# A change to a kernel

A Trainium2 kernel in raw Bass for eight cores. Each change is traced through the code before it is run; then its result is given, and at the end why.

## The inputs

From the reference program:

~~~python
D_MODEL = 1024
BATCH = 32
SEQ = 2048
DEPTH = 1
MIX_W = D_MODEL
POOL_W = (3 * D_MODEL) // 8
SSM_W = (3 * D_MODEL) // 8
ATT_W = D_MODEL - POOL_W - SSM_W
IN_W = 2 * MIX_W
POOL_WINDOWS = (2, 4, 8, 16)
POOL_GROUPS = len(POOL_WINDOWS)
POOL_GW = POOL_W // POOL_GROUPS
SSM_GROUP = 16
SSM_NG = SSM_W // SSM_GROUP
SSM_N = 64
DT_MIN = 1e-3
DT_MAX = 1e-1
N_MEM = 256
MEM_HEADS = 4
MEM_HD = ATT_W // MEM_HEADS
EPS = 1e-6
def setup_inputs(seed: int = 0) -> dict:
    key = jax.random.key(seed)
    ks = jax.random.split(key, 20)
    f32 = jnp.float32
    nrm = lambda k, shape, s: jax.random.normal(k, shape, f32) * s
    n_idx = jnp.arange(SSM_N, dtype=f32)
    a_re = -0.5 + nrm(ks[5], (DEPTH, SSM_NG, SSM_N), 1e-2)
    a_im = math.pi * n_idx[None, None, :] + nrm(ks[6], (DEPTH, SSM_NG, SSM_N), 1e-2)
    log_dt = jax.random.uniform(ks[7], (DEPTH, SSM_NG), f32, math.log(DT_MIN), math.log(DT_MAX))
    return {
        "x": nrm(ks[0], (BATCH, SEQ, D_MODEL), 1.0),
        "mem": nrm(ks[1], (BATCH, N_MEM, D_MODEL), 1.0),
        "g_pre": 1.0 + nrm(ks[2], (DEPTH, D_MODEL), 0.02),
        "w_in": nrm(ks[3], (DEPTH, D_MODEL, IN_W), D_MODEL ** -0.5),
        "w_pool": nrm(ks[4], (DEPTH, POOL_GROUPS, POOL_GW, POOL_GW), POOL_GW ** -0.5),
        "pool_scale": 1.0 + nrm(ks[8], (DEPTH, POOL_W), 0.02),
        "a_re": a_re,
        "a_im": a_im,
        "log_dt": log_dt,
        "b_re": nrm(ks[9], (DEPTH, SSM_NG, SSM_N, SSM_GROUP), (2 * SSM_GROUP) ** -0.5),
        "b_im": nrm(ks[10], (DEPTH, SSM_NG, SSM_N, SSM_GROUP), (2 * SSM_GROUP) ** -0.5),
        "c_re": nrm(ks[11], (DEPTH, SSM_NG, SSM_GROUP, SSM_N), (2 * SSM_N) ** -0.5),
        "c_im": nrm(ks[12], (DEPTH, SSM_NG, SSM_GROUP, SSM_N), (2 * SSM_N) ** -0.5),
        "d_skip": nrm(ks[13], (DEPTH, SSM_W), 1.0),
        "w_glu": nrm(ks[14], (DEPTH, SSM_W, 2 * SSM_W), SSM_W ** -0.5),
        "g_mem": 1.0 + nrm(ks[15], (DEPTH, D_MODEL), 0.02),
        "w_kv": nrm(ks[16], (DEPTH, D_MODEL, 2 * ATT_W), D_MODEL ** -0.5),
        "w_out": nrm(ks[17], (DEPTH, MIX_W, D_MODEL), MIX_W ** -0.5),
        "g_post": 1.0 + nrm(ks[18], (DEPTH, D_MODEL), 0.02),
    }
~~~

## The kernel

This version passes the check below. Parts that the changes do not touch are left out, as marked.

~~~python
import contextlib
import math
import numpy as np
import concourse.bass as bass
import concourse.mybir as mybir
from concourse.bass_utils import run_bass_kernel_spmd
F32 = mybir.dt.float32
BF16 = mybir.dt.bfloat16
AF = mybir.ActivationFunctionType
ALU = mybir.AluOpType
N_CORES = 8
D = 1024
# ... lines 13 to 18 left out
T = 1024
# ... lines 20 to 28 left out
    def v(self, dims=None, off=0, p0=0, np_=128):
        if dims is None:
            dims = [[1, self.n]]
        return bass.AP(self.tensor, self.off0 + p0 * self.pstep + off,
                       [[self.pstep, np_]] + [list(d) for d in dims])
class Sig:
    def __init__(self, nc, es, name, keys, unit=1):
        self.sem = es.enter_context(nc.semaphore(name))
        self.pos = {k: (i + 1) * unit for i, k in enumerate(keys)}
    def at(self, *key):
        return self.pos[key]
def build_nc(NB, L):
# ... lines 41 to 65 left out
    with contextlib.ExitStack() as es:
        def raw(name, n, dt):
            return es.enter_context(nc.sbuf_tensor(name, [128, n], dt))
        def sb(name, n, dt):
            return Area(raw(name, n, dt)[:])
        wi = sb("wi", 8 * 2048, BF16)
        wg = sb("wg", 3 * 768, BF16)
        wkv = sb("wkv", 8 * 512, BF16)
        W1 = [sb(f"W1{p}", 12 * 128, BF16) for p in "ri"]
        W3 = [sb(f"W3{p}", 12 * 128, BF16) for p in "ri"]
        Tg = sb("Tg", 24 * 128, BF16)
        cosT = sb("cosT", 12 * 129, F32)
        sinT = sb("sinT", 12 * 129, F32)
# ... lines 79 to 84 stand in the diff
        Vv = sb("Vv", 8 * 128, BF16)
        hT = sb("hT", 8 * 1024, BF16)
        xn = [sb(f"xn{k}", 1024, F32) for k in range(3)]
        hb = [sb(f"hb{k}", 1024, BF16) for k in range(2)]
        Um = sb("Um", 24 * 128, BF16)
        Ug = [sb(f"Ug{k}", 1024, BF16) for k in range(3)]
        Up = sb("Up", 3 * 1056, BF16)
# ... lines 92 to 102 left out
        late = raw("late", 11312, F32)
        lpos = [0]
        def carve(n, dt, reset=False):
# ... lines 106 to 108 left out
            c0 = lpos[0]
# ... lines 110 to 117 left out
        T1 = carve(2 * 4 * 129, F32)
        T2 = carve(516, F32)
        T3 = carve(516, F32)
# ... lines 121 to 123 left out
        sm = {k: carve(12, F32, k == "are") for k in ("are", "aim", "ldt", "dt", "ar", "ai", "c", "s", "t1", "t2",
# ... lines 125 to 131 left out
        tA, tB = Area(tAB.base[:, 0:864]), Area(tAB.base[:, 864:1728])
        Wr, Wi = carve(1536, F32), carve(1536, F32)
        CLr, CLi = carve(1728, F32), carve(1728, F32)
        identf = carve(128, F32)
# ... lines 136 to 138 left out
        Kb = Area(tAB.base.bitcast(BF16))
# ... lines 140 to 143 left out
        ps = es.enter_context(nc.psum_tensor("ps_all", [128, 4096], F32))
        tr = [Area(ps[:, 512 * k:512 * k + 512].bitcast(BF16)) for k in range(2)]
        pS = Area(ps[:, 0:1024])
        pA = Area(ps[:, 1024:2048])
        pB = Area(ps[:, 2048:3072])
        pX = Area(ps[:, 3072:4096])
        def sig(name, keys, unit=1):
            return Sig(nc, es, name, [k if isinstance(k, tuple) else (k,) for k in keys], unit)
        tn = range(N)
# ... lines 153 to 158 left out
        U = range(4)
        small_ld = sig("small_ld", range(5), 16)
        sm_ld = sig("sm_ld", range(3), 16)
        smb_ld = sig("smb_ld", range(4), 16)
        misc_ld = sig("misc_ld", range(4), 16)
        w_ld = [sig(f"w_stage{k}_ld", range(4), 16) for k in range(4)]
# ... lines 165 to 171 stand in the diff
        lam_arai = sig("lam_ar_ai", range(1))
        lam_trig = sig("lam_trig", range(4))
        w_cast = sig("w_cast", range(16))
# ... lines 175 to 179 left out
        Vones = sig("v_ones", range(1))
        wr_ready = sig("wr_ready", range(2))
        wtr = sig("w1_transposed", range(3))
        w1_cp = sig("w1_copied", range(3))
        cl_ready = sig("cl_ready", range(2))
# ... lines 185 to 191 stand in the diff
        fr_sq = sig("front_sq", fronts)
        fr_ms = sig("front_ms", fronts)
        fr_r = sig("front_rstd", fronts)
# ... lines 195 to 211 left out
        wedge = sig("window_edge", [(b, k) for b in range(NB) for k in range(3)])
        pdiff = sig("pool_diff", [(n, k) for n in tn for k in range(3)])
        pool_g = sig("pool_gated", [(n, k) for n in tn for k in range(3)])
# ... lines 215 to 223 stand in the diff
        ytr = sig("y_transposed", [(n, c) for n in tn for c in range(3)])
        yg_cp = sig("yg_copied", [(n, c) for n in tn for c in range(3)])
        glu_mm = sig("glu_matmul", [(n, u) for n in tn for u in range(6)])
        glu_t = sig("glu_tanh", [(n, u) for n in tn for u in range(6)])
        glu_m = sig("glu_mult", [(n, u) for n in tn for u in range(6)])
        ssm_g = sig("ssm_gated", [(n, u) for n in tn for u in range(6)])
        smm = sig("score_matmul", [(n, u, k) for n in tn for u in U for k in range(2)])
        pexp = sig("score_exp", [(n, u, k) for n in tn for u in U for k in range(2)])
# ... lines 232 to 248 left out
        def sync_program(e):
# ... lines 250 to 279 left out
            load(dsk, dskip_d, misc_ld, np_=16)
            load_front(("x", 0, 1))
            load_front(("x", 0, 2))
            for k in ("bre", "bim", "cre", "cim"):
                load(smb[k], sm_d[k], smb_ld)
            for j in range(3, 8):
# ... lines 286 to 299 stand in the diff
                    load_front(f)
                load_residual(n - 1, 0)
# ... lines 302 to 318 left out
        def scalar_program(e):
            def load_w(p):
                hf, dc = divmod(p, 8)
                e.dma_start(out=stage[p % 4].v(), in_=w_in_d[dc * 128:(dc + 1) * 128, hf * 1024:(hf + 1) * 1024]
                            ).then_inc(w_ld[p % 4].sem, 16)
            def cast_w(p):
                hf, dc = divmod(p, 8)
                e.wait_ge(w_ld[p % 4].sem, w_ld[p % 4].at(p // 4))
                m = 640 if hf == 0 else 1024
                e.activation(out=wi.v([[1, m]], off=dc * 2048 + hf * 1024), in_=stage[p % 4].v([[1, m]]), func=AF.Copy,
                             scale=small.v([[1, 1]], off=dc)).then_inc(w_cast.sem, 1)
            def square(front):
                q = fpos[front]
                e.wait_ge(x_ld[q % 3].sem, x_ld[q % 3].at(*front))
                if q > 0:
                    e.wait_ge(fr_sq.sem, fr_sq.at(*fronts[q - 1]))
                if q >= 3:
                    e.wait_ge(fr_h.sem, fr_h.at(*fronts[q - 3]))
                if q == 10:
                    e.wait_ge(kmm.sem, kmm.at(2))
                    e.wait_ge(w3_cp.sem, w3_cp.at(1))
                elif q > 10 and fronts[q - 1][2] == 7:
                    e.wait_ge(o_add.sem, o_add.at(fronts[q - 1][1] - 1, 7))
                unused = yaT if q < 10 else t1b
                e.activation(out=unused.v([[1, 1024]]), in_=xn[q % 3].v(), func=AF.Square,
                             accum_out=st_in.v([[1, 1]], off=4 * (q % 3))).then_inc(fr_sq.sem, 1)
            def hT_copy(n, j):
                e.wait_ge(fr_t.sem, fr_t.at("x", n, j))
                e.activation(out=hT.v([[1024, 8], [1, 128]], off=j * 128), in_=tr[j % 2].v([[128, 8], [1, 128]]),
                             func=AF.Copy).then_inc(hT_cp.sem, 1)
# ... lines 349 to 374 left out
            def den_inverse(n, u):
# ... lines 376 to 378 left out
                e.activation(out=ld.v(np_=64), in_=pX.v([[1, 512]], p0=64, np_=64), func=AF.Ln).then_inc(den.sem, 1)
# ... lines 380 to 391 left out
            def y_gelu(n, c):
# ... lines 393 to 395 left out
                e.activation(out=Um.v([[16, 8], [384, 8], [1, 16]], off=c * 128),
                             in_=pX.v([[128, 8], [16, 8], [1, 16]]), func=AF.Gelu_apprx_tanh).then_inc(gelu.sem, 1)
# ... lines 398 to 408 stand in the diff
                e.wait_ge(gmm.sem, gmm.at(n, k))
                if c == 6:
                    e.wait_ge(pvmm.sem, pvmm.at(n, 3))
                elif c == 7:
                    e.wait_ge(att_g.sem, att_g.at(n, 0))
                out = attg.v() if c >= 6 else Gt.v([[1, 1024]], off=c * 1024)
                e.activation(out=out, in_=(pA if k % 2 else pB).v(), func=AF.Silu).then_inc(gate.sem, 1)
            def kT_copy(b):
                e.wait_ge(kvmm.sem, kvmm.at(b, 0))
                e.activation(out=kT.v(), in_=pX.v([[1, 512]]), func=AF.Copy, scale=0.125).then_inc(kT_cp.sem, 1)
# ... lines 419 to 425 left out
            e.activation(out=sm["dt"].v(), in_=sm["ldt"].v(), func=AF.Exp).then_inc(lam_dt.sem, 1)
            e.wait_ge(lam_arai.sem, 1)
            e.activation(out=sm["mag"].v(), in_=sm["ar"].v(), func=AF.Exp).then_inc(lam_trig.sem, 1)
            e.activation(out=rQ.v(), in_=sm["ar"].v(), func=AF.Exp, scale=float(Q)).then_inc(lam_trig.sem, 1)
            e.activation(out=sm["s"].v(), in_=sm["ai"].v(), func=AF.Sin, scale=1.0 / 64).then_inc(lam_trig.sem, 1)
            e.activation(out=sm["c"].v(), in_=sm["ai"].v(), func=AF.Sin, scale=1.0 / 64,
                         bias=sm["hp"].v([[1, 1]])).then_inc(lam_trig.sem, 1)
            e.wait_ge(misc_ld.sem, misc_ld.at(3))
            e.activation(out=identb.v(), in_=identf.v(), func=AF.Copy).then_inc(ident_cp.sem, 1)
# ... lines 435 to 440 stand in the diff
                    e.activation(out=wi.v([[128, 3], [1, dims[1][1]]], off=dc * 2048 + 640 + o),
                                 in_=pX.v(dims, off=512 * (dc % 2) + off), func=AF.Copy,
                                 scale=small.v([[1, 1]], off=dc)).then_inc(fold_cp.sem, 1)
            for dc in range(8):
                cast_w(dc)
# ... lines 446 to 448 left out
                e.activation(out=wT[dc % 2].v(np_=96), in_=pA.v([[1, 512]], off=512 * (dc % 2), np_=96),
                             func=AF.Copy).then_inc(foldT_cp.sem, 1)
                e.wait_ge(w_cast.sem, w_cast.at(dc))
# ... lines 452 to 473 stand in the diff
            score_exp(0, 0, 1)
            den_inverse(0, 0)
# ... lines 476 to 491 left out
            for r in range(3):
                e.wait_ge(wtr.sem, wtr.at(r))
                for part in range(2):
                    ins = e.activation(out=W1[part].v([[1, 512]], off=512 * r), in_=pX.v([[1, 512]], off=512 * part),
                                       func=AF.Copy)
                ins.then_inc(w1_cp.sem, 1)
            e.wait_ge(cl_ready.sem, cl_ready.at(1))
# ... lines 499 to 509 stand in the diff
            yg_copy(0, 1)
            y_gelu(0, 2)
            yg_copy(0, 2)
            for n in range(1, N):
# ... lines 514 to 518 left out
                for j in range(8):
# ... lines 520 to 522 left out
                    if j + 3 < 8:
                        square(("x", n, j + 3))
                q_copy(n, 0)
                ug_copy(n, 0)
# ... lines 527 to 538 stand in the diff
                yg_copy(n, 0)
                pool_copy(n, 2)
# ... lines 541 to 558 left out
        def vector_program(e):
            cnt = [0]
# ... lines 561 to 573 left out
            def fill(out, val):
                e.memset(out, val).then_inc(vset.sem, 1)
                cnt[0] += 1
            def cp(out, a):
                if cnt[0]:
                    e.wait_ge(vset.sem, cnt[0])
                e.tensor_copy(out=out, in_=a).then_inc(vset.sem, 1)
                cnt[0] += 1
            t1, t2 = sm["t1"], sm["t2"]
            def cmul(outr, outi, ar_, ai_, br_, bi_, m1, m2):
                tt(m1, ar_, br_, ALU.mult)
                tt(m2, ai_, bi_, ALU.mult)
                tt(outr, m1, m2, ALU.subtract)
                tt(m1, ar_, bi_, ALU.mult)
                tt(m2, ai_, br_, ALU.mult)
                tt(outi, m1, m2, ALU.add)
            def csquare(cr, ci_):
                tt(t1.v(), cr.v(), cr.v(), ALU.mult)
                tt(t2.v(), ci_.v(), ci_.v(), ALU.mult)
                tt(ci_.v(), cr.v(), ci_.v(), ALU.mult)
                ts(ci_.v(), ci_.v(), 2.0, ALU.mult)
                tt(cr.v(), t1.v(), t2.v(), ALU.subtract)
            def h_scale(front):
                q = fpos[front]
                e.wait_ge(fr_r.sem, fr_r.at(*front))
                if q >= 2:
                    e.wait_ge(fr_t.sem, fr_t.at(*fronts[q - 2]))
                e.tensor_scalar(out=hb[q % 2].v(), in0=xn[q % 3].v(), scalar1=st_in.v([[1, 1]], off=4 * (q % 3) + 2),
                                scalar2=None, op0=ALU.mult).then_inc(fr_h.sem, 1)
            def u_copy(n, j):
                e.wait_ge(umm.sem, umm.at(n, j))
                e.tensor_copy(out=Um.v([[128, 24], [1, 16]], off=16 * j),
                              in_=pB.v([[16, 24], [1, 16]], off=512 * (j % 2))).then_inc(um_cp.sem, 1)
            def glu_mult(n, u):
                e.wait_ge(glu_t.sem, glu_t.at(n, u))
                if u > 0:
                    e.wait_ge(ssm_g.sem, ssm_g.at(n, u - 1))
                e.scalar_tensor_tensor(out=T3.v([[1, 512]]), in0=T2.v([[1, 512]]), scalar=1.0, in1=pX.v([[1, 512]]),
                                       op0=ALU.add, op1=ALU.mult).then_inc(glu_m.sem, 1)
            def carry_in(n, c):
                dst = T1.v([[516, 2], [129, 4], [1, 1]])
                if c > 0:
                    e.wait_ge(rout.sem, rout.at(n, c - 1, 7))
                elif n > 0:
                    e.wait_ge(rout.sem, rout.at(n - 1, 2, 7))
# ... lines 619 to 624 stand in the diff
                    e.tensor_copy(out=dst, in_=Hc.v([[12, 2], [1, 4], [1, 1]], off=4 * c)).then_inc(car_in.sem, 1)
            def rotate_in(n, c):
                d = [[128, 4], [1, 128]]
# ... lines 628 to 664 stand in the diff
                    if part == 1:
                        e.wait_ge(rout.sem, rout.at(n, c, 3))
                    e.tensor_tensor(out=T2.v(), in0=gr, in1=p, op=ALU.mult).then_inc(rout.sem, 1)
                    e.tensor_tensor(out=T3.v(), in0=gi, in1=q_, op=ALU.mult).then_inc(rout.sem, 1)
                    e.wait_ge(rout.sem, rout.at(n, c, 4 * part + 1))
                    e.tensor_tensor(out=Hs[c % 2].v([[128, 4], [1, 128]], off=512 * part), in0=T2.v(g), in1=T3.v(g),
                                    op=op).then_inc(rout.sem, 1)
                    e.tensor_tensor(out=Hc.v([[1, 4], [1, 1]], off=12 * part + 4 * c), in0=T2.v(one, off=128),
                                    in1=T3.v(one, off=128), op=op).then_inc(rout.sem, 1)
# ... lines 674 to 682 left out
            def att_scale(n, u):
                a, half = divmod(u, 2)
                e.wait_ge(den.sem, den.at(n, u, 2))
                if u == 0 and n > 0:
                    e.wait_ge(att_g.sem, att_g.at(n - 1, 1))
                for hh in range(2):
                    e.tensor_tensor(out=yaT.v([[1, 512]], off=1024 * a + 512 * half, p0=64 * hh, np_=64),
                                    in0=pX.v([[1, 512]], off=512 * hh, p0=64 * hh, np_=64),
                                    in1=ld.v(p0=64 * hh, np_=64), op=ALU.mult).then_inc(ya.sem, 1)
            def window_sum(n, k):
# ... lines 693 to 697 left out
                for h, (p0, np_, w) in enumerate(((0, 96, WINDOWS[k]), (96, 32, 16))):
                    e.tensor_tensor_scan(out=SS[k % 2].v([[1, 1040]], p0=p0, np_=np_),
                                         data0=Up.v([[1, 1040]], off=k * 1056 + 16, p0=p0, np_=np_),
                                         data1=Up.v([[1, 1040]], off=k * 1056 + 16 - w, p0=p0, np_=np_), initial=0.0,
# ... lines 702 to 711 left out
            def mem_copy(b):
                for j in range(2):
                    e.wait_ge(fr_t.sem, fr_t.at("m", b, j))
                    e.tensor_tensor(out=Um.v([[256, 8], [1, 128]], off=j * 128), in0=tr[j].v([[128, 8], [1, 128]]),
                                    in1=small.v([[1, 8], [0, 128]], off=8), op=ALU.mult).then_inc(memT_cp.sem, 1)
            def V_copy(b):
                e.wait_ge(kvmm.sem, kvmm.at(b, 1))
                for hh in range(2):
                    for mc in range(2):
                        e.tensor_copy(out=Vv.v([[512, 2], [1, 64]], off=(2 * hh + mc) * 128 + 64 * hh),
                                      in_=pX.v([[128, 2], [1, 64]], off=512 + 256 * mc + 64 * hh)).then_inc(V_cp.sem, 1)
# ... lines 723 to 727 left out
            tt(sm["ar"].v(), sm["are"].v(), sm["dt"].v(), ALU.mult)
            tt(sm["ai"].v(), sm["aim"].v(), sm["dt"].v(), ALU.mult, lam_arai)
            fill(Lr.v(one_), 1.0)
# ... lines 731 to 747 stand in the diff
            tt(t2.v(), sm["aim"].v(), sm["aim"].v(), ALU.mult)
            tt(dn.v(), t1.v(), t2.v(), ALU.add)
            e.wait_ge(vset.sem, cnt[0])
            e.reciprocal(out=dn.v(), in_=dn.v()).then_inc(vset.sem, 1)
            cnt[0] += 1
            tt(t1.v(), lm1.v(), sm["are"].v(), ALU.mult)
            tt(t2.v(), lam_i, sm["aim"].v(), ALU.mult)
            tt(cr.v(), t1.v(), t2.v(), ALU.add)
            tt(cr.v(), cr.v(), dn.v(), ALU.mult)
            tt(t1.v(), lam_i, sm["are"].v(), ALU.mult)
# ... lines 758 to 783 stand in the diff
            def w1_tables(half):
                o = 6 * half
                er, ei = Er.v([[1, 6], [12, 8], [0, 16]], off=o), Ei.v([[1, 6], [12, 8], [0, 16]], off=o)
                br = smb["bre"].v([[16, 6], [0, 8], [1, 16]], off=16 * o)
                bi = smb["bim"].v([[16, 6], [0, 8], [1, 16]], off=16 * o)
                d = [[128, 6], [16, 8], [1, 16]]
                cmul(Wr.v(d, off=128 * o), Wi.v(d, off=128 * o), er, ei, br, bi, tA.v(d), tB.v(d))
                e.wait_ge(vset.sem, cnt[0])
                e.nop().then_inc(wr_ready.sem, 1)
            def cl_tables(half):
# ... lines 794 to 802 left out
                tt(tB.v(d), lr, cim, ALU.mult)
                e.wait_ge(vset.sem, cnt[0])
                e.scalar_tensor_tensor(out=CLi.v(d, off=144 * o), in0=tA.v(d), scalar=-1.0, in1=tB.v(d), op0=ALU.mult,
                                       op1=ALU.subtract).then_inc(vset.sem, 1)
                cnt[0] += 1
# ... lines 808 to 834 stand in the diff
                                in0=pX.v([[128, 8], [1, 16]], np_=16), in1=Dg.v([[16, 8], [1, 16]], off=128 * r, np_=16),
                                op=ALU.add).then_inc(k_cp.sem, 1)
                e.tensor_copy(out=Kb.v([[128, 8], [1, 112]], off=1024 * r + 16, np_=16),
                              in_=pX.v([[128, 8], [1, 112]], off=16, np_=16)).then_inc(k_cp.sem, 1)
            window_sum(0, 0)
            e.wait_ge(k_cp.sem, k_cp.at(5))
# ... lines 841 to 904 left out
        def gpsimd_program(e):
            def front_rstd(front):
                q = fpos[front]
                o = 4 * (q % 3)
                e.wait_ge(fr_sq.sem, fr_sq.at(*front))
                e.tensor_scalar(out=st_in.v([[1, 1]], off=o + 1), in0=st_in.v([[1, 1]], off=o), scalar1=1.0 / D,
                                scalar2=EPS, op0=ALU.mult, op1=ALU.add).then_inc(fr_ms.sem, 1)
                e.wait_ge(fr_ms.sem, fr_ms.at(*front))
                e.tensor_tensor(out=st_in.v([[1, 1]], off=o + 2), in0=st_in.v([[1, 1]], off=o + 1),
                                in1=small.v([[1, 1]], off=20), op=ALU.pow).then_inc(fr_r.sem, 1)
# ... lines 915 to 927 left out
            def residual(n, j):
                e.wait_ge(o_n.sem, o_n.at(n, j))
                e.wait_ge(xr_ld[j % 2].sem, xr_ld[j % 2].at(n, j))
                e.tensor_tensor(out=xr[j % 2].v(), in0=xr[j % 2].v(), in1=t1f.v(), op=ALU.add).then_inc(o_add.sem, 1)
# ... lines 932 to 942 left out
            def halo_move(n):
                e.wait_ge(pdiff.sem, pdiff.at(n, 2))
                if tiles[n + 1][1] == 0:
                    e.memset(Up.v([[1056, 3], [1, 16]], off=16), 0.0).then_inc(halo.sem, 1)
# ... lines 947 to 959 stand in the diff
            for j in range(3, 8):
                front_rstd(("x", 0, j))
            front_rstd(("m", 0, 0))
            front_rstd(("m", 0, 1))
            e.wait_ge(fold_cp.sem, fold_cp.at(15))
            e.memset(Up.v([[1056, 3], [1, 32]]), 0.0).then_inc(halo.sem, 1)
            def ahead(n):
                q = fpos["x", n, 7] + 1 if n > 0 else 10
                for k in range(3):
                    front_rstd(fronts[q + k])
            att_gate(0, 0)
# ... lines 971 to 977 stand in the diff
            for k in range(3):
                pool_gate(0, k)
# ... lines 980 to 1008 left out
        def tensor_program(e):
            def transposes(front):
                q = fpos[front]
                kind, n, j = front
                e.wait_ge(fr_h.sem, fr_h.at(*front))
                if kind == "x" and j >= 2:
                    e.wait_ge(hT_cp.sem, hT_cp.at(n, j - 2))
                elif kind == "m":
                    if n == 0:
                        e.wait_ge(ug_cp.sem, ug_cp.at(0, 2))
                    else:
                        e.wait_ge(yg_cp.sem, yg_cp.at(n * NT - 1, 2))
                elif n > 0 and tiles[n][1] == 0:
                    e.wait_ge(memT_cp.sem, memT_cp.at(tiles[n][0], j))
                elif n > 0:
                    e.wait_ge(yg_cp.sem, yg_cp.at(n - 1, 1 + j))
                for dc in range(8):
                    ins = e.transpose(tr[j % 2].v([[1, 128]], off=dc * 128), hb[q % 2].v([[1, 128]], off=dc * 128),
                                      identb.v())
                ins.then_inc(fr_t.sem, 1)
            def u_block(n, j):
                e.wait_ge(hT_cp.sem, hT_cp.at(n, j))
                if j >= 2:
                    e.wait_ge(um_cp.sem, um_cp.at(n, j - 2))
                elif n > 0:
                    e.wait_ge(gate.sem, gate.at(n - 1, 6))
                for dc in range(8):
                    ins = e.matmul(pB.v([[1, 384]], off=512 * (j % 2)), lhsT=hT.v([[1, 128]], off=dc * 1024 + j * 128),
                                   rhs=wi.v([[1, 384]], off=dc * 2048), start=dc == 0, stop=dc == 7)
                ins.then_inc(umm.sem, 1)
# ... lines 1039 to 1052 left out
            def proj_half(bank, col, h):
                for dc in range(8):
                    ins = e.matmul(bank.v([[1, 512]], off=512 * h), lhsT=wi.v([[1, 128]], off=dc * 2048 + col),
# ... lines 1056 to 1067 left out
            def u_transpose(n, c):
# ... lines 1069 to 1075 left out
                for k in range(8):
                    ins = e.transpose(tr[c % 2].v([[1, 128]], off=k * 128),
                                      Um.v([[1, 128]], off=(8 * c + k) * 128), identb.v())
                ins.then_inc(utr.sem, 1)
            def state_in(n, c):
                e.wait_ge(ug_cp.sem, ug_cp.at(n, c))
                if n == 0 and c == 0:
                    e.wait_ge(w1_cp.sem, w1_cp.at(2))
                    e.wait_ge(k_cp.sem, k_cp.at(5))
# ... lines 1085 to 1088 left out
                elif c == 1:
                    e.wait_ge(rin.sem, rin.at(n, 0, 4))
                else:
                    e.wait_ge(gelu.sem, gelu.at(n, 0))
                for pp in range(4):
                    for part in range(2):
                        for h in range(2):
                            p, g = 4 * c + pp, 8 * c + 2 * pp + h
                            ins = e.matmul(pX.v([[1, 128]], off=512 * part + 128 * pp, p0=64 * h, np_=64),
                                           lhsT=W1[part].v([[1, 64]], off=p * 128 + 64 * h),
                                           rhs=Ug[c].v([[1, 128]], off=(2 * pp + h) * 128), start=True, stop=True)
                ins.then_inc(xmm.sem, 1)
# ... lines 1101 to 1107 stand in the diff
                        e.wait_ge(ya.sem, ya.at(n, 3, 1))
                elif c == 1:
                    e.wait_ge(rin.sem, rin.at(n, 2, 4))
# ... lines 1111 to 1117 left out
                e.wait_ge(rout.sem, rout.at(n, c, 6))
                for pp in range(4):
                    for part in range(2):
                        for h in range(2):
                            ins = e.matmul(pX.v([[1, 128]], off=512 * h + 128 * pp),
                                           lhsT=Hs[c % 2].v([[1, 128]], off=512 * part + 128 * pp, p0=64 * h, np_=64),
                                           rhs=W3[part].v([[1, 128]], off=(4 * c + pp) * 128, p0=64 * h, np_=64),
                                           start=False, stop=part == 1 and pp == 3)
                ins.then_inc(ymm.sem, 1)
            def y_transpose(n, c):
# ... lines 1128 to 1133 stand in the diff
                    ins = e.transpose(tr[(c + 1) % 2].v([[1, 128]], off=j * 128),
                                      Um.v([[1, 128]], off=j * 384 + c * 128), identb.v())
                ins.then_inc(ytr.sem, 1)
            def scores(n, u, mc):
                a, half = divmod(u, 2)
# ... lines 1139 to 1146 left out
                else:
                    e.wait_ge(pexp.sem, pexp.at(n, u - (1 - mc), 1 - mc))
                for hh in range(2):
                    ins = e.matmul(pS.v([[1, 512]], off=512 * hh),
# ... lines 1151 to 1154 left out
            def values(n, u):
# ... lines 1156 to 1163 left out
                for hh in range(2):
                    for mc in range(2):
                        ins = e.matmul(pX.v([[1, 512]], off=512 * hh),
# ... lines 1167 to 1169 left out
            def pool_chunk(n, k, h):
# ... lines 1171 to 1178 left out
                ins = proj_half(pB if k == 1 else pA, 640 + 128 * k, h)
# ... lines 1180 to 1212 left out
            def memory_kv(b):
# ... lines 1214 to 1221 left out
                for a in range(2):
                    for dc in range(8):
                        ins = e.matmul(pX.v([[1, 256]], off=256 * a), lhsT=wkv.v([[1, 128]], off=dc * 512 + a * 128),
                                       rhs=Um.v([[1, 256]], off=dc * 256), start=dc == 0, stop=dc == 7)
                ins.then_inc(kvmm.sem, 1)
                for mc in range(2):
                    for dc in range(8):
                        ins = e.matmul(pX.v([[1, 256]], off=512 + 256 * mc),
# ... lines 1230 to 1232 left out
            def fold():
                e.wait_ge(misc_ld.sem, misc_ld.at(3))
                for dc in range(8):
# ... lines 1236 to 1238 left out
                    for gi in range(4):
                        ins = e.transpose(pA.v([[1, 128]], off=512 * (dc % 2) + 128 * gi, np_=96),
# ... lines 1241 to 1245 left out
            def fold_matmul(dc):
# ... lines 1247 to 1251 left out
                for gi in range(4):
                    ins = e.matmul(pX.v([[1, 96]], off=512 * (dc % 2) + 96 * gi),
                                   lhsT=wT[dc % 2].v([[1, 128]], off=128 * gi, np_=96),
                                   rhs=wps.v([[1, 96]], off=96 * gi, np_=96), start=True, stop=True)
                ins.then_inc(fold_mm.sem, 1)
            def state_tables():
                for r in range(3):
# ... lines 1259 to 1261 left out
                    else:
                        e.wait_ge(w1_cp.sem, w1_cp.at(r - 1))
                    for pp in range(4):
                        for part, W in enumerate((Wr, Wi)):
# ... lines 1266 to 1296 stand in the diff
            q_chunk(0, 1)
            u_transpose(0, 2)
            memory_kv(0)
# ... lines 1300 to 1427 left out
        for p0, p1, w in ((0, 96, WINDOWS[k]), (96, 128, 16)):
# ... lines 1429 to 1435 left out
    sm = lambda a: f(a.reshape(12, 128).T)
# ... lines 1437 to 1444 left out
def kernel(**inputs):
    x = np.asarray(inputs["x"], dtype=np.float32)
    mem = np.asarray(inputs["mem"], dtype=np.float32)
    B, L, _ = x.shape
# ... lines 1449 to 1462 left out
~~~

## The check

Each version is built for the chip and then run in the instruction-level simulator with its race detector on. The run must end, and the outputs must be finite and agree with the reference within bounds. A version can fail by a data race, a semaphore race, a deadlock, NaN or inf, wrong values, a read of memory that it has not written, or a refusal by the build. The simulator fills memory that was never written with NaN and refuses most reads of bytes that still belong to an earlier tile.

## Change 1, to the kernel above

~~~diff
--- before.py
+++ after.py
@@ -79,6 +79,7 @@
         rQ = sb("rQ", 12, F32)
         gpost = sb("gpost", 1024, F32)
         identb = sb("identb", 128, BF16)
+        shift = sb("shift", 240, BF16)
         ctab = sb("ctab", 48, F32)
         small = sb("small", 32, F32)
         kT = sb("kT", 2 * 256, BF16)
@@ -165,7 +166,9 @@
         wkv_ld = sig("wkv_ld", range(8), 16)
         wg_ld = sig("wg_ld", range(3), 16)
         wo_ld = sig("wo_ld", range(8), 16)
-        T_ld = sig("T_ld", range(8), 16)
+        tmm = sig("t_matmul", range(3))
+        t_cp = sig("t_copied", range(3))
+        shift_set = sig("shift_set", range(2))
         vset = sig("v_setup", range(1000))
         ident_cp = sig("ident_copied", range(1))
         lam_dt = sig("lam_dt", range(1))
@@ -185,7 +188,6 @@
         w3_cp = sig("w3_copied", range(2))
         kmm = sig("k_matmul", range(3))
         k_cp = sig("k_copied", range(6))
-        t_zero = sig("t_zero", range(1))
         up_zero = sig("up_zero", range(1))
         wo_scaled = sig("wo_scaled", range(3))
         x_ld = [sig(f"x{k}_ld", [f for q, f in enumerate(fronts) if q % 3 == k], 16) for k in range(3)]
@@ -215,9 +217,10 @@
         gmm = sig("gate_matmul", [(n, k) for n in tn for k in range(8)])
         gate = sig("gate_silu", [(n, k) for n in tn for k in range(8)])
         xmm = sig("state_in_matmul", [(n, c) for n in tn for c in range(3)])
-        car_in = sig("carry_in", [(n, c) for n in tn for c in range(3)])
+        car_in = sig("carry_in", [(n, c, k) for n in tn for c in range(3) for k in range(2)])
         rin = sig("rotate_in", [(n, c, k) for n in tn for c in range(3) for k in range(6)])
-        scan = sig("state_scan", [(n, c, k) for n in tn for c in range(3) for k in range(8)])
+        decay = sig("decay_rows", [(n, c) for n in tn for c in range(3)])
+        scan = sig("state_scan", [(n, c, k) for n in tn for c in range(3) for k in range(2)])
         rout = sig("rotate_out", [(n, c, k) for n in tn for c in range(3) for k in range(8)])
         ymm = sig("y_matmul", [(n, c) for n in tn for c in range(3)])
         gelu = sig("y_gelu", [(n, c) for n in tn for c in range(3)])
@@ -286,14 +289,8 @@
                 load_front(("x", 0, j))
             for f in fronts[8:13]:
                 load_front(f)
-            e.wait_ge(k_cp.sem, k_cp.at(5))
-            e.wait_ge(t_zero.sem, 1)
-            for j in range(8):
-                w = 128 - 16 * j
-                e.dma_start(out=Tg.v([[128, 24], [1, w]], off=16 * j, p0=16 * j, np_=16),
-                            in_=Kb.v([[128, 24], [1, w]], np_=16)).then_inc(T_ld.sem, 16)
             e.wait_ge(w3_cp.sem, w3_cp.at(1))
-            e.wait_ge(T_ld.sem, T_ld.at(7))
+            e.wait_ge(t_cp.sem, t_cp.at(2))
             for n in range(1, N):
                 q0 = fpos["x", n, 0] if tiles[n][1] else fpos["m", tiles[n][0], 0]
                 for f in fronts[q0 + 3:fpos["x", n, 7] + 1]:
@@ -398,11 +395,18 @@
             def yg_copy(n, c):
                 e.wait_ge(ytr.sem, ytr.at(n, c))
                 e.activation(out=Ug[c].v(), in_=tr[(c + 1) % 2].v(), func=AF.Copy).then_inc(yg_cp.sem, 1)
+            def decay_rows(n, c):
+                if c > 0:
+                    e.wait_ge(rout.sem, rout.at(n, c - 1, 7))
+                elif n > 0:
+                    e.wait_ge(ssm_g.sem, ssm_g.at(n - 1, 5))
+                e.activation(out=T3.v([[129, 4], [1, 128]], off=1), in_=rQ.v([[1, 4], [0, 128]], off=4 * c),
+                             func=AF.Copy).then_inc(decay.sem, 1)
             def pool_copy(n, k):
                 e.wait_ge(pmm.sem, pmm.at(n, k))
                 if k == 0:
                     e.wait_ge(halo.sem, halo.at(n))
-                e.activation(out=Up.v([[1, 8], [8, 128]], off=k * 1056 + 32), in_=(pB if k == 1 else pA).v(),
+                e.activation(out=Up.v([[1, 1024]], off=k * 1056 + 32), in_=(pB if k == 1 else pA).v([[1, 128], [128, 8]]),
                              func=AF.Copy).then_inc(pool_cp.sem, 1)
             def gate_silu(n, k):
                 c = GATES[k]
@@ -435,6 +439,8 @@
             e.wait_ge(small_ld.sem, small_ld.at(4))
             for j in range(3):
                 square(("x", 0, j))
+            hT_copy(0, 0)
+            hT_copy(0, 1)
             def fold_copy(dc):
                 e.wait_ge(fold_mm.sem, fold_mm.at(dc))
                 for gi0, o, off, dims in ((0, 0, 0, [[96, 3], [1, 96]]), (3, 96, 288, [[32, 3], [1, 32]])):
@@ -452,22 +458,25 @@
                 load_w(dc + 4)
                 if dc > 0:
                     fold_copy(dc - 1)
+                if 2 <= dc <= 4:
+                    square(("x", 0, dc + 1))
             fold_copy(7)
-            for j in range(8):
-                hT_copy(0, j)
-                if j + 3 < 8:
-                    square(("x", 0, j + 3))
-                cast_w(8 + j)
+            for j in range(2, 10):
+                if j < 8:
+                    hT_copy(0, j)
                 if j < 4:
-                    e.wait_ge(w_cast.sem, w_cast.at(8 + j))
-                    load_w(12 + j)
+                    square(("x", 0, j + 4))
+                elif j >= 8:
+                    square(("m", 0, j - 8))
+                cast_w(6 + j)
+                if j < 6:
+                    e.wait_ge(w_cast.sem, w_cast.at(6 + j))
+                    load_w(10 + j)
             q_copy(0, 0)
             ug_copy(0, 0)
             ug_copy(0, 1)
             q_copy(0, 1)
             ug_copy(0, 2)
-            square(("m", 0, 0))
-            square(("m", 0, 1))
             kT_copy(0)
             score_exp(0, 0, 0)
             pool_copy(0, 0)
@@ -499,11 +508,17 @@
             for part, C in enumerate((CLr, CLi)):
                 e.activation(out=W3[part].v([[128, 12], [1, 128]]), in_=C.v([[144, 12], [1, 128]], off=16),
                              func=AF.Copy).then_inc(w3_cp.sem, 1)
+            for r in range(3):
+                e.wait_ge(tmm.sem, tmm.at(r))
+                e.activation(out=Tg.v([[1, 1024]], off=1024 * r), in_=pS.v(), func=AF.Copy).then_inc(t_cp.sem, 1)
+            decay_rows(0, 0)
             gate_silu(0, 5)
+            decay_rows(0, 1)
             if N > 1:
                 square_ahead(0)
             gate_silu(0, 6)
             y_gelu(0, 0)
+            decay_rows(0, 2)
             gate_silu(0, 7)
             yg_copy(0, 0)
             y_gelu(0, 1)
@@ -527,12 +542,16 @@
                 ug_copy(n, 1)
                 q_copy(n, 1)
                 ug_copy(n, 2)
+                decay_rows(n, 0)
                 for u in U:
                     score_exp(n, u, 0)
                     out_square(n - 1, 2 * u)
                     score_exp(n, u, 1)
                     den_inverse(n, u)
                     out_square(n - 1, 2 * u + 1)
+                    if u == 1:
+                        decay_rows(n, 1)
+                decay_rows(n, 2)
                 y_gelu(n, 0)
                 pool_copy(n, 0)
                 pool_copy(n, 1)
@@ -619,6 +638,7 @@
                 else:
                     e.wait_ge(w3_cp.sem, w3_cp.at(1))
                     e.wait_ge(kmm.sem, kmm.at(2))
+                e.memset(T3.v([[129, 4], [1, 1]]), 0.0).then_inc(car_in.sem, 1)
                 if tiles[n][1] == 0:
                     e.memset(dst, 0.0).then_inc(car_in.sem, 1)
                 else:
@@ -628,37 +648,35 @@
                 g = [[129, 4], [1, 128]]
                 xre, xim = pX.v(d), pX.v(d, off=512)
                 cs, sn = cosT.v(g, off=516 * c + 1), sinT.v(g, off=516 * c + 1)
-                a, b_ = T2.v(d), T3.v(d)
+                a, re, im = T2.v(d), T1.v(g, off=1), T1.v(g, off=517)
                 e.wait_ge(xmm.sem, xmm.at(n, c))
                 if c == 0 and n > 0:
                     e.wait_ge(ssm_g.sem, ssm_g.at(n - 1, 5))
                 if c > 0:
                     e.wait_ge(rout.sem, rout.at(n, c - 1, 7))
+                e.tensor_tensor(out=re, in0=xim, in1=sn, op=ALU.mult).then_inc(rin.sem, 1)
                 e.tensor_tensor(out=a, in0=xre, in1=cs, op=ALU.mult).then_inc(rin.sem, 1)
-                e.tensor_tensor(out=b_, in0=xim, in1=sn, op=ALU.mult).then_inc(rin.sem, 1)
                 e.wait_ge(rin.sem, rin.at(n, c, 1))
-                e.tensor_tensor(out=T1.v(g, off=1), in0=a, in1=b_, op=ALU.add).then_inc(rin.sem, 1)
+                e.tensor_tensor(out=re, in0=a, in1=re, op=ALU.add).then_inc(rin.sem, 1)
+                e.tensor_tensor(out=im, in0=xre, in1=sn, op=ALU.mult).then_inc(rin.sem, 1)
                 e.wait_ge(rin.sem, rin.at(n, c, 2))
                 e.tensor_tensor(out=a, in0=xim, in1=cs, op=ALU.mult).then_inc(rin.sem, 1)
-                e.tensor_tensor(out=b_, in0=xre, in1=sn, op=ALU.mult).then_inc(rin.sem, 1)
                 e.wait_ge(rin.sem, rin.at(n, c, 4))
-                e.tensor_tensor(out=T1.v(g, off=517), in0=a, in1=b_, op=ALU.subtract).then_inc(rin.sem, 1)
+                e.tensor_tensor(out=im, in0=a, in1=im, op=ALU.subtract).then_inc(rin.sem, 1)
             def scans(n, c):
                 e.wait_ge(rin.sem, rin.at(n, c, 5))
-                e.wait_ge(car_in.sem, car_in.at(n, c))
+                e.wait_ge(car_in.sem, car_in.at(n, c, 1))
+                e.wait_ge(decay.sem, decay.at(n, c))
                 for part in range(2):
-                    for pp in range(4):
-                        o = 516 * part + 129 * pp
-                        e.tensor_tensor_scan(out=T1.v([[1, 128]], off=o + 1),
-                                             data0=rQ.v([[0, 128]], off=4 * c + pp), data1=T1.v([[1, 128]], off=o + 1),
-                                             initial=T1.v([[1, 1]], off=o), op0=ALU.mult,
-                                             op1=ALU.add).then_inc(scan.sem, 1)
+                    g = T1.v([[1, 516]], off=516 * part)
+                    e.tensor_tensor_scan(out=g, data0=T3.v(), data1=g, initial=0.0, op0=ALU.mult,
+                                         op1=ALU.add).then_inc(scan.sem, 1)
             def rotate_out(n, c):
                 gr, gi = T1.v([[1, 516]]), T1.v([[1, 516]], off=516)
                 cs, sn = cosT.v([[1, 516]], off=516 * c), sinT.v([[1, 516]], off=516 * c)
                 g = [[129, 4], [1, 128]]
                 one = [[129, 4], [1, 1]]
-                e.wait_ge(scan.sem, scan.at(n, c, 7))
+                e.wait_ge(scan.sem, scan.at(n, c, 1))
                 if c == 2:
                     e.wait_ge(ymm.sem, ymm.at(n, 0))
                 for part, (p, q_, op) in enumerate(((cs, sn, ALU.subtract), (sn, cs, ALU.add))):
@@ -731,17 +749,43 @@
             fill(Li.v(one_), 0.0)
             e.wait_ge(misc_ld.sem, misc_ld.at(3))
             tt(wps.v(np_=96), wps.v(np_=96), psc.v(np_=96), ALU.mult, wps_ready)
+            h_scale(("x", 0, 0))
+            h_scale(("x", 0, 1))
             e.wait_ge(lam_trig.sem, 4)
             for _ in range(6):
                 csquare(sm["c"], sm["s"])
             tt(lam_r, sm["mag"].v(), sm["c"].v(), ALU.mult)
             tt(lam_i, sm["mag"].v(), sm["s"].v(), ALU.mult)
-            e.wait_ge(vset.sem, cnt[0])
-            h_scale(("x", 0, 0))
-            h_scale(("x", 0, 1))
-            for k in range(2, 9):
+            for _ in range(3):
+                csquare(sm["c"], sm["s"])
+            h_scale(("x", 0, 2))
+            h_scale(("x", 0, 3))
+            pr, pi_ = sm["pwr"], sm["pwi"]
+            cp(pr.v(), sm["c"].v())
+            cp(pi_.v(), sm["s"].v())
+            fill(cosT.v([[129, 12], [1, 1]]), 1.0)
+            fill(sinT.v([[129, 12], [1, 1]]), 0.0)
+            def double_tables(m):
+                w = min(m, 129 - m)
+                prb, pib = pr.v([[1, 12], [0, w]]), pi_.v([[1, 12], [0, w]])
+                c0, s0 = cosT.v([[129, 12], [1, w]]), sinT.v([[129, 12], [1, w]])
+                c1, s1 = cosT.v([[129, 12], [1, w]], off=m), sinT.v([[129, 12], [1, w]], off=m)
+                cmul(c1, s1, c0, s0, prb, pib, tA.v([[w, 12], [1, w]]), tB.v([[w, 12], [1, w]]))
+                if m < 128:
+                    csquare(pr, pi_)
+            def powers(k):
                 cmul(Lr.v(one_, off=k * F), Li.v(one_, off=k * F), Lr.v(one_, off=(k - 1) * F),
                      Li.v(one_, off=(k - 1) * F), lam_r, lam_i, t1.v(), t2.v())
+            for j in range(8):
+                u_copy(0, j)
+                if j + 4 < 8:
+                    h_scale(("x", 0, j + 4))
+                elif j < 6:
+                    h_scale(("m", 0, j - 4))
+                if j < 7:
+                    powers(2 + j)
+                if j < 4:
+                    double_tables(1 << j)
             lm1, dn, cr, ci_ = sm["ai"], sm["dt"], sm["cr"], sm["ci"]
             ts(lm1.v(), lam_r, -1.0, ALU.add)
             tt(t1.v(), sm["are"].v(), sm["are"].v(), ALU.mult)
@@ -758,26 +802,10 @@
             tt(t2.v(), lm1.v(), sm["aim"].v(), ALU.mult)
             tt(ci_.v(), t1.v(), t2.v(), ALU.subtract)
             tt(ci_.v(), ci_.v(), dn.v(), ALU.mult)
-            for _ in range(3):
-                csquare(sm["c"], sm["s"])
-            pr, pi_ = sm["pwr"], sm["pwi"]
-            cp(pr.v(), sm["c"].v())
-            cp(pi_.v(), sm["s"].v())
-            fill(cosT.v([[129, 12], [1, 1]]), 1.0)
-            fill(sinT.v([[129, 12], [1, 1]]), 0.0)
-            m = 1
-            while m <= 128:
-                w = min(m, 129 - m)
-                prb, pib = pr.v([[1, 12], [0, w]]), pi_.v([[1, 12], [0, w]])
-                c0, s0 = cosT.v([[129, 12], [1, w]]), sinT.v([[129, 12], [1, w]])
-                c1, s1 = cosT.v([[129, 12], [1, w]], off=m), sinT.v([[129, 12], [1, w]], off=m)
-                cmul(c1, s1, c0, s0, prb, pib, tA.v([[w, 12], [1, w]]), tB.v([[w, 12], [1, w]]))
-                if m < 128:
-                    csquare(pr, pi_)
-                m *= 2
             for j in range(8):
                 cp(Rr.v(one_, off=j * F), Lr.v(one_, off=(7 - j) * F))
                 cp(Ri.v(one_, off=j * F), Li.v(one_, off=(7 - j) * F))
+            mem_copy(0)
             d8 = [[12, 8], [1, 12]]
             b8 = [[0, 8], [1, 12]]
             cmul(Er.v(d8), Ei.v(d8), Rr.v(d8), Ri.v(d8), cr.v(b8), ci_.v(b8), e1.v(d8), e2.v(d8))
@@ -808,27 +836,23 @@
                 e.wait_ge(vset.sem, cnt[0])
                 e.nop().then_inc(cl_ready.sem, 1)
             e.wait_ge(smb_ld.sem, smb_ld.at(3))
-            for j in range(8):
-                if j + 2 < 8:
-                    h_scale(("x", 0, j + 2))
-                if j == 0:
-                    w1_tables(0)
-                elif j == 1:
-                    w1_tables(1)
-                if j >= 1:
-                    u_copy(0, j - 1)
-            u_copy(0, 7)
-            h_scale(("m", 0, 0))
-            h_scale(("m", 0, 1))
+            e.wait_ge(Vones.sem, 1)
+            w1_tables(0)
+            V_copy(0)
+            w1_tables(1)
+            double_tables(16)
             cl_tables(0)
-            mem_copy(0)
+            att_scale(0, 0)
             cl_tables(1)
-            e.wait_ge(Vones.sem, 1)
-            V_copy(0)
+            att_scale(0, 1)
+            double_tables(32)
+            att_scale(0, 2)
+            double_tables(64)
+            att_scale(0, 3)
+            double_tables(128)
             d16 = [[16, 24], [1, 16]]
             tt(Dg.v(d16, np_=16), identf.v([[0, 24], [1, 16]], np_=16), dsk.v([[1, 24], [0, 16]], np_=16), ALU.mult)
-            for u in U:
-                att_scale(0, u)
+            e.wait_ge(vset.sem, cnt[0])
             for r in range(3):
                 e.wait_ge(kmm.sem, kmm.at(r))
                 e.tensor_tensor(out=Kb.v([[128, 8], [1, 16]], off=1024 * r, np_=16),
@@ -947,13 +971,16 @@
                 else:
                     e.tensor_copy(out=Up.v([[1056, 3], [1, 16]], off=16),
                                   in_=Up.v([[1056, 3], [1, 16]], off=1040)).then_inc(halo.sem, 1)
+            e.memset(Vv.v(), 1.0).then_inc(Vones.sem, 1)
+            e.memset(shift.v(), 0.0).then_inc(shift_set.sem, 1)
+            for j in range(3):
+                front_rstd(("x", 0, j))
+            e.wait_ge(shift_set.sem, 1)
+            e.tensor_copy(out=shift.v([[1, 16]], off=112, np_=16), in_=identf.v([[1, 16]], np_=16)).then_inc(
+                shift_set.sem, 1)
             for dc in range(8):
                 e.dma_start(out=wkv.v([[1, 512]], off=dc * 512), in_=w_kv_d[dc * 128:(dc + 1) * 128, :]).then_inc(
                     wkv_ld.sem, 16)
-            e.memset(Vv.v(), 1.0).then_inc(Vones.sem, 1)
-            e.memset(Tg.v(), 0.0).then_inc(t_zero.sem, 1)
-            for j in range(3):
-                front_rstd(("x", 0, j))
             for c in range(3):
                 e.dma_start(out=wg.v([[1, 768]], off=c * 768), in_=w_glu_d[c * 128:(c + 1) * 128, :]).then_inc(
                     wg_ld.sem, 16)
@@ -971,7 +998,7 @@
             att_gate(0, 1)
             e.wait_ge(kmm.sem, kmm.at(2))
             e.wait_ge(w3_cp.sem, w3_cp.at(1))
-            e.wait_ge(T_ld.sem, T_ld.at(7))
+            e.wait_ge(t_cp.sem, t_cp.at(2))
             for c in range(8):
                 e.dma_start(out=wo.v([[1, 1024]], off=c * 1024), in_=w_out_d[c * 128:(c + 1) * 128, :]).then_inc(
                     wo_ld.sem, 16)
@@ -1101,7 +1128,7 @@
             def y_out(n, c):
                 if c == 0:
                     if n == 0:
-                        e.wait_ge(T_ld.sem, T_ld.at(7))
+                        e.wait_ge(t_cp.sem, t_cp.at(2))
                         e.wait_ge(w3_cp.sem, w3_cp.at(1))
                         e.wait_ge(rin.sem, rin.at(n, 1, 4))
                     else:
@@ -1128,6 +1155,8 @@
                 e.wait_ge(gelu.sem, gelu.at(n, c))
                 if c < 2:
                     e.wait_ge(pexp.sem, pexp.at(n, 3, 1))
+                    if n == 0:
+                        e.wait_ge(t_cp.sem, t_cp.at(2))
                 else:
                     e.wait_ge(yg_cp.sem, yg_cp.at(n, 0))
                 for j in range(8):
@@ -1266,31 +1295,48 @@
                             ins = e.transpose(pX.v([[1, 128]], off=512 * part + 128 * pp),
                                               W.v([[1, 128]], off=(4 * r + pp) * 128), identf.v())
                     ins.then_inc(wtr.sem, 1)
-                for r in range(3):
-                    if r == 0:
-                        e.wait_ge(cl_ready.sem, cl_ready.at(1))
-                        e.wait_ge(w1_cp.sem, w1_cp.at(2))
-                    else:
-                        e.wait_ge(k_cp.sem, k_cp.at(2 * r - 1))
-                    for pp in range(4):
-                        for h in range(2):
-                            p = 4 * r + pp
-                            o = pX.v([[1, 128]], off=512 * h + 128 * pp, np_=16)
-                            e.matmul(o, lhsT=Wr.v([[1, 16]], off=p * 128 + 112, p0=64 * h, np_=64),
-                                     rhs=CLr.v([[1, 128]], off=p * 144, p0=64 * h, np_=64), start=True, stop=False)
-                            ins = e.matmul(o, lhsT=Wi.v([[1, 16]], off=p * 128 + 112, p0=64 * h, np_=64),
-                                           rhs=CLi.v([[1, 128]], off=p * 144, p0=64 * h, np_=64), start=False,
-                                           stop=True)
-                    ins.then_inc(kmm.sem, 1)
+                for r in range(4):
+                    if r < 3:
+                        k_matrix(r)
+                    if r > 0:
+                        t_matrix(r - 1)
+            def k_matrix(r):
+                if r == 0:
+                    e.wait_ge(cl_ready.sem, cl_ready.at(1))
+                    e.wait_ge(w1_cp.sem, w1_cp.at(2))
+                else:
+                    e.wait_ge(k_cp.sem, k_cp.at(2 * r - 1))
+                for pp in range(4):
+                    for h in range(2):
+                        p = 4 * r + pp
+                        o = pX.v([[1, 128]], off=512 * h + 128 * pp, np_=16)
+                        e.matmul(o, lhsT=Wr.v([[1, 16]], off=p * 128 + 112, p0=64 * h, np_=64),
+                                 rhs=CLr.v([[1, 128]], off=p * 144, p0=64 * h, np_=64), start=True, stop=False)
+                        ins = e.matmul(o, lhsT=Wi.v([[1, 16]], off=p * 128 + 112, p0=64 * h, np_=64),
+                                       rhs=CLi.v([[1, 128]], off=p * 144, p0=64 * h, np_=64), start=False, stop=True)
+                ins.then_inc(kmm.sem, 1)
+            def t_matrix(r):
+                e.wait_ge(k_cp.sem, k_cp.at(2 * r + 1))
+                if r == 0:
+                    e.wait_ge(shift_set.sem, 2)
+                    e.wait_ge(pexp.sem, pexp.at(0, 3, 1))
+                else:
+                    e.wait_ge(t_cp.sem, t_cp.at(r - 1))
+                for half in range(2):
+                    for j in range(8):
+                        d = [[128, 4], [1, 128 - 16 * j]]
+                        ins = e.matmul(pS.v(d, off=512 * half + 16 * j), lhsT=shift.v([[1, 128]], off=112 - 16 * j, np_=16),
+                                       rhs=Kb.v(d, off=1024 * r + 512 * half, np_=16), start=j == 0, stop=j == 7)
+                ins.then_inc(tmm.sem, 1)
             e.wait_ge(ident_cp.sem, 1)
+            transposes(("x", 0, 0))
+            transposes(("x", 0, 1))
             fold()
+            e.wait_ge(w_cast.sem, w_cast.at(7))
             for j in range(8):
-                transposes(("x", 0, j))
-                if j == 1:
-                    e.wait_ge(w_cast.sem, w_cast.at(7))
-                if j >= 1:
-                    u_block(0, j - 1)
-            u_block(0, 7)
+                u_block(0, j)
+                if j + 2 < 8:
+                    transposes(("x", 0, j + 2))
             q_chunk(0, 0)
             u_transpose(0, 0)
             u_transpose(0, 1)
~~~

### Trace

1. Hunks in order.
- `shift`, 240 bf16 columns, is added.
- Semaphores `tmm`, `t_cp`, `shift_set` and `decay` come in; `T_ld` and `t_zero` go. `car_in` has 2 keys per chunk, `scan` has 2.
- Sync loses the eight Kb-to-Tg DMAs.
- Scalar gains `decay_rows` (writes T3) and pS-to-Tg copies; the `pool_copy` AP is turned round; front squares move.
- Vector: `carry_in` clears T3 columns, `rotate_in` works in T1 and T2, the scans merge, and setup is reordered.
- Gpsimd builds `shift` and drops the Tg memset.
- PE: `y_out` and `y_transpose` wait on `t_cp`; `k_matrix` and `t_matrix` are split out; transposes and `u_block` are reordered.

2. `shift` reads `identf`. Is the load complete? Gpsimd has only `wait_ge(shift_set.sem, 1)`, but the three `front_rstd` calls before it wait for `fr_sq`. Scalar issues those squares after `wait_ge(misc_ld.sem, misc_ld.at(3))` and the `identb` copy. The load is therefore ordered. The memset precedes the copy through value 1, and PE waits for 2. Both ops are SBUF to SBUF.

3. Values of `t_matrix`. `shift[k,112+k]=1` for k<16. With `off=112-16*j`, lhsT has a one at m=16j+k. For j=0 the matmul covers 4×128=512 columns with start. For j=3 the width is 80, output offset 48, and Kb columns 0..79 land on partitions 48..63. For j=7 the width is 16, the last slice is 112-112=0, and columns 0..127 are in range; j=0 ends at 240. Rows outside the block add zeros, so the lower part is zero, as the memset used to give. Start clears a bank's bits and j=0 then writes all of it, so later adds land on set bits, as the Trainium skill's PSUM page describes. Each half is one bank.

4. pS is banks 0 and 1, as is `tr`. Does anything else still use them? `t_matrix(0)` waits for `pexp.at(0, 3, 1)`, the last score read. r=1 and 2 wait for `t_cp.at(r-1)`. `y_transpose` c=0,1 waits for `t_cp.at(2)`, and c=2 follows `yg_cp(n,0)`. Transposes of tile 1 wait for yg copies or `memT_cp`; memory transposes of a later batch wait for yg. The banks are handed over cleanly.

5. Kb aliases tA/tB. The last `double_tables(128)` uses them; the new `e.wait_ge(vset.sem, cnt[0])` stands before the k copies. m=64 gives w=64, 768 of 864 columns; m=128 gives w=1. The calls are m = 1, 2, 4, 8, then 16 to 128, each once, with `csquare` between. `powers` runs k=2..8. Table values are unchanged.

6. Startup cycle? Scalar squares x0..x2, then waits on `hT_copy(0,0)`. PE `transposes(x,0,0)` needs vector `h_scale`, which now stands before `wait_ge(lam_trig.sem, 4)`. Scalar issued the trig before. Squares 3, 4, 5 in the fold loop need `fr_h` of fronts 0, 1, 2; `h_scale(2)` needs `fr_t(0)`. No fold result is needed there.
 Middle trip: square(6) needs `fr_h(3)`, given before vector waits for `umm(0,0)`. Vector j=3 scales front 7 after `u_copy(0,3)`; it needs square(7) (which needs `fr_h(4)`) and `fr_t(5)`, and PE reaches transposes(5) after `u_block(0,3)`.
 Last: vector j=4 asks for front m0. Its square follows `hT_copy(0,7)`, which needs transposes(7) after `u_block(0,5)`, which needs `um_cp(0,3)`, already given. m1 follows likewise. The chain advances.
 Weight staging: cast 8..15, loads 12..15, each load after the cast of its own slot (`w_cast.at(6+j)`).

7. Moved vector setup. `mem_copy(0)` needs memory transposes, which need `ug_cp(0,2)`; all u copies precede it. It overwrites Um, but `fr_t("m")` already follows the u transposes. `V_copy` and the attention scales sit between tables that wait only on vset. k copies still follow all of them.

8. `state_tables` runs k0, k1, t0, k2, t1, t2. t1 waits for `t_cp.at(0)`; scalar reaches that after the W3 copies, which need `cl_ready` and the wtr transposes issued earlier in the same function. Vector's k copies need only kmm. No cycle appears.

9. Rotation. Increments: 0 xim·sn, 1 xre·cs, 2 re, 3 xre·sn, 4 xim·cs, 5 im. `rin.at(..,1)` covers 0 and 1 before the add; `rin.at(..,2)` covers the read of `a` before it is overwritten; `at(..,4)` covers the rest. All pX reads end at index 4, the value PE waits for. Formulas match the old ones.

10. Scans. T3 columns 0, 129, 258, 387 are zero, so the carry in T1 restarts each chain; the other columns hold rQ. `scans` waits for `car_in.at(n,c,1)` and `decay.at(n,c)`. `rotate_out` reuses T3 only after both scans. The next decay and memset wait for `rout.at(n,c-1,7)`, all eight. rQ was written before vector passed `lam_trig` 4, and scalar has since waited on vector.

11. T3 at n=0: `decay_rows(0,0)` follows the third `tmm`, hence `k_cp` 5 and the Kb reads. `carry_in(0,0)` waits for w3 and kmm. Kb does not lie under T3.

12. T3 at n>0: `carry_in(n,0)` waits only for `rout(n-1,2,7)` before its memset, while T3 still serves the glu product of tile n-1, and the reader is behind `ssm_g`. Is the reader ordered? `rotate_in(n,0)` and `decay_rows(n,0)` do wait for `ssm_g(n-1,5)`; the memset itself does not. The call order in vector's tile loop and the gating body are left out. If the call follows the tile's fronts, and the gate precedes tile n's rstd work on gpsimd, `h_scale` orders it through `fr_r`. The printed lines neither prove nor refute this; it stays the weakest access.

13. Decay placement. `decay_rows(0,1)` needs `rout(0,0,7)`, with no ymm wait for c=0; `decay_rows(0,2)` follows `y_gelu(0,0)`, and `rout(0,1,7)` needs no ymm either. At n≥1 `decay_rows(n,1)` follows unit 1's `den_inverse`; it would lock if vector ran `scans(n,1)` before `att_scale(n,0)`, in left-out lines.

14. `pool_copy`: output 8i+j takes pA column 128j+i on both sides. `shift` adds 480 bytes per partition, and semaphores rise by two.

15. Fronts, tables, Toeplitz build and scans all close. The riskiest new access is the T3 memset in `carry_in(n,0)`, a possible race whose closing would rest on the gpsimd and vector order; nothing printed makes it certain. The forecast is a pass, with a data race as the main alternative.

Verdict before the run: it passes the check (chance of passing: 64 in 100).

### Result

The version failed with a data race.

~~~text
RaceCondition: Single-core race (core 0)
WRITE(late) without proper synchronization with prior op READ(late) which is Pool instruction #75, but this WRITE is only synchronized with Pool instructions through #74.
Prior Instruction I-4557 :  PL TensorTensor out=[dt.bfloat16@Gt_set+5632:[[8192, 128], [1, 512]]] in=[dt.float32@late_set+8716:[[11312, 128], [1, 512]], dt.bfloat16@Gt_set+5632:[[8192, 128], [1, 512]]] op=AluOpType.mult  update:S[ssm_gated]++1
Current Instruction I-2940 : DVE Memset out=[dt.float32@late_set+8716:[[11312, 128], [129, 4]]] mode=Const constant=0  update:S[carry_in]++1
Prior Instruction Traceback:
  File 
~~~

## Trying a fix

Step 12 found it: the DVE Memset of `T3` in `carry_in(n, 0)` (`late` 8716, `[129, 4]`) is ordered only through Pool #74, while Pool #75, updating `ssm_gated`, reads those bytes. The memset itself needs `ssm_g.at(n - 1, 5)`.

~~~diff
--- before.py
+++ after.py
@@ -639,4 +639,6 @@
                     e.wait_ge(w3_cp.sem, w3_cp.at(1))
                     e.wait_ge(kmm.sem, kmm.at(2))
+                if c == 0 and n > 0:
+                    e.wait_ge(ssm_g.sem, ssm_g.at(n - 1, 5))
                 e.memset(T3.v([[129, 4], [1, 1]]), 0.0).then_inc(car_in.sem, 1)
                 if tiles[n][1] == 0:
~~~

The wait puts the memset behind every gating read of the previous tile, as `rotate_in` and `decay_rows` already do. The reported read, which needs the glu product from vector, ran before the memset, so the wait should not close a cycle. No count changes, and chunks 1 and 2 keep their `rout` wait. The remaining risk is a second fault later in tile 1, where the merged scans and the decay rows meet left-out lines. Chance of passing: 84 in 100.

The patched version passed the check.

The run confirms that ordering the memset behind `ssm_g.at(n - 1, 5)` clears the race and deadlocks nothing; the patched version was not run on a chip. The patch cures the fault and keeps the whole change. It holds all of `carry_in(n, 0)`, its T1 write included, and whatever vector issues between it and `rotate_in(n, 0)`, until the previous tile's last gate is done; that part of vector's tile loop is left out. With the new wait in place, the printed one in `rotate_in` looks redundant, since the memset comes first.

## Why change 1 failed

The deciding rule is in the message and the code: engines run independently and only a semaphore orders them, as the Trainium skill's big-picture page says. Before the change `carry_in` wrote only T1, whose last users `rout` covers, and T3 was first written for the new tile in `rotate_in`, behind its wait on Pool. A chip could give wrong values: four columns of the last gate operand could be zeroed early.

The trace in hindsight. Step 12 found the exact pair and asked the right question, then left it open: "The printed lines neither prove nor refute this". Steps 12 and 15 let a hypothetical order through `h_scale`, `fr_r` and the gpsimd program stand in for a wait. The printed code gave a stronger sign: `rotate_in` and the new `decay_rows` both carried an explicit wait for `ssm_g.at(n - 1, 5)`, and only the memset, the other new write, had none. The patched version gives it the same wait.

Step 10's "The next decay and memset wait for `rout.at(n,c-1,7)`" holds for c > 0 only. No second fault showed.

To carry over. When a change adds a write to a scratch buffer in an earlier helper than its old first writer, check that something at or before the new write, a wait in the helper or an order already established, puts it after the buffer's last use on another engine. A wait that the engine reaches only after the write does not protect it.
